# A change to a kernel

A Trainium2 kernel in Tile for eight cores. Each change is traced through the code before it is run; then its result is given, and at the end why.

## The inputs

From the reference program:

~~~python
D_MODEL = 2048
BATCH = 1
SEQ = 1024
DEPTH = 1
CHUNK = 64
D_MIX = D_MODEL
EPS = 1e-6
A_WIDTH = D_MIX // 4
A_GROUPS = 4
A_GDIM = A_WIDTH // A_GROUPS
A_BLOCK = 128
B_HEAD_DIM = 64
B_HEADS = (D_MIX // 2) // B_HEAD_DIM
B_KV_HEADS = 4
B_GQA = B_HEADS // B_KV_HEADS
B_WIDTH = B_HEADS * B_HEAD_DIM
B_KV_WIDTH = B_KV_HEADS * B_HEAD_DIM
WINDOW = 128
WIN_CHUNKS = WINDOW // CHUNK
BAND = WIN_CHUNKS * CHUNK
C_WIDTH = D_MIX - A_WIDTH - B_WIDTH
POOL_SIZES = (2, 4, 8, 16)
C_GROUPS = 4
C_GDIM = C_WIDTH // C_GROUPS
REL_BUCKETS = 32
REL_MAX_DIST = 128
IN_SIZES = (A_WIDTH, A_WIDTH, A_WIDTH,
            B_WIDTH, B_KV_WIDTH, B_KV_WIDTH, B_WIDTH,
            C_WIDTH, C_WIDTH)
D_IN = A_WIDTH * 3 + B_WIDTH * 2 + B_KV_WIDTH * 2 + C_WIDTH * 2
kernel_name = "hybrid_gmlp_swa_pool_streaming_encoder"
_drawn_inputs = setup_float32
def setup_float32(seed: int = 0) -> dict:
    key = jax.random.key(0)
    ks = jax.random.split(key, 13)
    f32 = jnp.float32
    n = lambda k, shape: jax.random.normal(k, shape, dtype=f32)
    return {
        "x": n(ks[0], (BATCH, SEQ, D_MODEL)),
        "norm_g": 1.0 + 0.1 * n(ks[1], (DEPTH, D_MODEL)),
        "w_in": n(ks[2], (DEPTH, D_MODEL, D_IN)) * D_MODEL ** -0.5,
        "a_ln_g": 1.0 + 0.1 * n(ks[3], (DEPTH, A_WIDTH)),
        "a_ln_b": 0.1 * n(ks[4], (DEPTH, A_WIDTH)),
        "a_w_s": n(ks[5], (DEPTH, A_GROUPS, A_BLOCK, A_BLOCK)) * A_BLOCK ** -0.5,
        "a_b_s": 1.0 + 0.1 * n(ks[6], (DEPTH, A_GROUPS, A_BLOCK)),
        "b_sinks": n(ks[7], (DEPTH, B_HEADS)),
        "rel_bias": 0.5 * n(ks[8], (REL_BUCKETS, B_HEADS)),
        "c_w_pool": n(ks[9], (DEPTH, C_GROUPS, C_GDIM, C_GDIM)) * C_GDIM ** -0.5,
        "c_scale": 1.0 + 0.1 * n(ks[10], (DEPTH, C_WIDTH)),
        "w_out": n(ks[11], (DEPTH, D_MIX, D_MODEL)) * D_MIX ** -0.5,
        "final_g": 1.0 + 0.1 * n(ks[12], (D_MODEL,)),
    }
def setup_float32(seed=0):
    import zlib
    import numpy as np
    out = dict(_drawn_inputs(seed))
    spreads = {}
    factors = {'a_ln_g': 3.791,
     'a_ln_b': 3.707,
     'a_b_s': 2.991,
     'b_sinks': 33.159,
     'rel_bias': 3.246,
     'c_scale': 2.752}
    for name, (base, spread) in spreads.items():
        noise = np.random.default_rng([zlib.crc32(name.encode()), seed]).standard_normal(out[name].shape)
        drawn = base * np.exp(spread * noise) if base else spread * noise
        out[name] = __import__('jax').numpy.asarray(drawn.astype(out[name].dtype))
    for name, factor in factors.items():
        out[name] = (out[name] * factor).astype(out[name].dtype)
    return out
def setup_inputs():
    return {k: jnp.asarray(v).astype(jnp.bfloat16) for k, v in setup_float32(0).items()}
~~~

## The kernel

This version passes the check below. Lines that stand in the diff are not repeated here, as marked.

~~~python
import math
import numpy as np
import ml_dtypes
from concourse import mybir, bass
from concourse.libnrt import PhysicalAddress, get_dma_mask_from_physical, logical_to_physical_core_id
bf = mybir.dt.bfloat16
f32 = mybir.dt.float32
ACTF = mybir.ActivationFunctionType
OP = mybir.AluOpType
AX = mybir.AxisListType
EPS = 1e-6
NEG = -1e30
def input_shard_spec():
    q = ("core_b", "hbm")
    return {
        "x": (None, "core_a", q),
        "norm_g": (None, q), "a_ln_g": (None, q), "a_ln_b": (None, q),
        "a_w_s": (None, q, None, None), "a_b_s": (None, q, None),
        "b_sinks": (None, q), "rel_bias": (None, q),
        "c_w_pool": (None, q, None, None), "c_scale": (None, q),
        "w_out": (None, None, q), "final_g": (q,),
    }
def _buckets(rel):
    nb = 16
    ret = (rel > 0).astype(np.int32) * nb
    n = np.abs(rel)
    me = nb // 2
    large = me + (np.log(np.maximum(n, 1).astype(np.float32) / me)
                  / np.float32(math.log(128 / me)) * (nb - me)).astype(np.int32)
    large = np.minimum(large, nb - 1)
    return (ret + np.where(n < me, n, large)).astype(np.int32)
def _tables():
    cb = np.zeros((128, 576), np.float32)
    i = np.arange(128)
    cb[i, i] = 1.0
    d = np.arange(64)
    cb[d, 128 + d] = 0.125
    cb[d, 128 + 64 + d] = 0.125
    cb[64 + d, 256 + d] = 1.0
    cb[64 + d, 256 + 64 + d] = 1.0
    m = np.arange(191)
    cb[_buckets(m - 127), 384 + m] = 1.0
    cb[32, 384 + 191] = 1.0
    pf = np.zeros((8, 32), np.float32)
    mk = np.zeros((8, 128), np.float32)
    for r in range(8):
        h, c = r // 4, r % 4
        w = 2 << c
        pf[r, 0:3] = [c >= 1, c >= 2, c >= 3]
        pf[r, 3] = 1.0 / w
        pf[r, 4] = float(h)
        t = np.arange(1, 17)
        pf[r, 8:24] = (w / np.minimum(t, w)) if h == 0 else 1.0
        if h == 0:
            mk[r, 0:64] = NEG
    return cb, pf, mk
def _peers(arm):
    base = arm.logical - arm.logical % 8
    ph = [logical_to_physical_core_id(base + r, arm.node_id_4, trn_type="TRN2") for r in range(8)]
    return arm.logical % 8, ph
def kernel(tc, ins, outs):
    nc = tc.nc
    V, S, G, T = nc.vector, nc.scalar, nc.gpsimd, nc.tensor
    out = outs[0]
    x, w_in, w_out = ins["x"], ins["w_in"], ins["w_out"]
    cb_np, pf_np, mk_np = _tables()
    cb_d = nc.inline_tensor(cb_np.astype(ml_dtypes.bfloat16), name="ctab")
    pf_d = nc.inline_tensor(pf_np, name="pftab")
    mk_d = nc.inline_tensor(mk_np.astype(ml_dtypes.bfloat16), name="mktab")
    from contextlib import ExitStack
    with ExitStack() as st:
        sb = st.enter_context(tc.sbuf_pool(name="sb", bufs=1))
        wk = st.enter_context(tc.sbuf_pool(name="wk", bufs=2))
        ps = st.enter_context(tc.psum_pool(name="ps", bufs=1))
        dr = st.enter_context(tc.tile_pool(name="dr", bufs=1, space=bass.MemoryType.DRAM))
        cb = sb.tile([128, 576], bf, name="cb")
        ident = cb[:, 0:128]
        selk = cb[:, 128:256]
        selv = cb[:, 256:384]
        oneh = cb[0:33, 384:576]
        vec = sb.tile([32, 128], bf, name="vec")
        xr = sb.tile([128, 4, 512], bf, name="xr")
        def xload(i, eng):
# ... lines 84 to 98 stand in the diff
        dstA = sb.tile([128, 3, 2, 512], bf, name="dstA")
        fin = sb.tile([128, 4, 8, 2, 129], f32, name="fin")
        ssx = sb.tile([128, 8], f32, name="ssx")
        wz = sb.tile([128, 512], bf, name="wz")
        V.memset(wz[:], 0.0)
# ... lines 104 to 121 stand in the diff
                g = r - r % 4
                for src, dst_of_slot, sem in items:
                    dsts = []
                    for k in range(4):
                        if g + k == r:
                            continue
                        pa = PhysicalAddress.from_phys(ph[g + k])
                        slot = (r - (g + k)) % 4 - 1
                        dsts.append(bass.Dst(dst_of_slot(slot), rid=pa.rid, pnc=pa.pnc, write_sem=sem.sem))
                    cc.remote_dma_fused([bass.RemoteDMATransfer(dma_engine_mask=0xFFFF, srcs=[src], dsts=dsts)])
        def gather(src, dst_of_slot, sem, acquire):
            sends([(src, dst_of_slot, sem)])
            cc.wait_inc(sem, 48, acquire=acquire)
        def wload(eng, name, j, width, start, groups=1, stride=0):
            r0 = ((pid + j) % 4) * 512
            t = sb.tile([128, 4, groups * width], bf, name=f"{name}{j}")
            for g in range(groups):
                eng.dma_start(out=t[:, :, g * width:(g + 1) * width], in_=w_in[0, bass.ds(r0, 512), bass.ds(start + g * stride, width)].rearrange("(k p) e -> p k e", p=128))
            return t
        wq, wkv, wva, wuag, wgb, wxgc = [], [], [], [], [], []
        def load1(j, eng):
            wq.append(wload(eng, "wq", j, 256, c * 256 + 1536))
            wgb.append(wload(eng, "wgb", j, 256, c * 256 + 3072))
        load1(0, nc.sync)
        load1(1, nc.scalar)
        ones1 = sb.tile([1, 128], bf, name="ones1")
        V.memset(ones1[:], 1.0)
        nhalf = sb.tile([128, 8], f32, name="nhalf")
        G.memset(nhalf[:], -0.5)
        qbd = []
        for i in range(2):
            t = sb.tile([128, 8, 128], bf, name=f"qbd{i}")
            G.memset(t[:], 0.0)
            qbd.append(t)
        EARLY = {mybir.EngineType.PE, mybir.EngineType.DVE, mybir.EngineType.Activation}
        with tc.manual_schedule(engines=EARLY):
            junk = sb.tile([128, 512], bf, name="junk")
            for b in range(4):
                S.activation(junk[:], xr[:, b, :], ACTF.Square, accum_out=ssx[:, b:b + 1])
            eps = sb.tile([128, 1], f32, name="eps")
            V.memset(eps[:], EPS)
            nc.sync.dma_start(out=cb[:, 128:576], in_=cb_d[:, 128:576])
            relb = sb.tile([33, 4], bf, name="relb")
            nc.sync.dma_start(out=relb[0:32, :], in_=ins["rel_bias"][:, :])
            nc.sync.dma_start(out=relb[32:33, :], in_=ins["b_sinks"][0:1, :])
# ... lines 167 to 174 stand in the diff
                load1(j, nc.sync)
            def wps(shape, dt, name):
                return ps.tile(shape, dt, name=name, tag="w", bufs=3)
            warm = wps([128, 512], f32, "warm")
            for i in range(9):
                T.matmul(warm[:], wz[:, 0:128], wz[:], start=True, stop=True)
            vps = wps([128, 8], bf, "vps")
            vecT = sb.tile([128, 8], f32, name="vecT")
            T.transpose(vps[:, 0:4], vec[0:4, :], ident[0:4, 0:4])
            V.tensor_copy(vecT[:, 0:4], vps[:, 0:4])
            wkeep = ps.tile([128, 256], f32, name="wkeep", tag="hal")
            for k in range(4):
                tp = wps([128, 512], bf, "tp")
                T.matmul(wkeep[:], wz[:, 0:128], wz[:, 0:256], start=True, stop=True)
                for b in range(4):
                    T.transpose(tp[:, 128 * b:128 * b + 128], xr[:, b, k * 128:(k + 1) * 128], ident)
                V.tensor_scalar(xT[:, k, :], tp[:], vecT[:, k:k + 1], None, OP.mult)
            def xpiece(k):
                return (xT[:, k], lambda s: xT[:, 4 + 4 * s + k], cc.sems[k])
            sends([xpiece(0), xpiece(1), (ssx[:], lambda s: dstX[:, s, :], cc.sems[4]), xpiece(2), xpiece(3)])
# ... lines 195 to 214 stand in the diff
                wva.append(wload(nc.sync, "wva", j, 128, c * 128 + 512))
            aw = sb.tile([128, 128], bf, name="aw")
            nc.sync.dma_start(out=aw[:], in_=ins["a_w_s"][0, 0])
            abs_ = sb.tile([1, 128], bf, name="abs_")
            nc.sync.dma_start(out=abs_[:], in_=ins["a_b_s"][0, 0:1, :])
            alb = sb.tile([128, 128], bf, name="alb")
            nc.sync.dma_start(out=alb[:], in_=ins["a_ln_b"][0:1, :].partition_broadcast(128))
            for j in range(4):
                wuag.append(wload(nc.sync, "wuag", j, 128, c * 128, 2, 1024))
            for j in range(4):
                wxgc.append(wload(nc.sync, "wxgc", j, 128, c * 128 + 4096, 2, 512))
            wpl = sb.tile([128, 128], bf, name="wpl")
            nc.sync.dma_start(out=wpl[:], in_=ins["c_w_pool"][0, 0])
            gbc = sb.tile([128, 512], bf, name="gbc")
            nc.sync.dma_start(out=gbc[:], in_=ins["final_g"][None, :].partition_broadcast(128))
            woB, woAC = [], []
            for j in range(4):
                cj = (pid + j) % 4
                t = sb.tile([128, 2, 512], bf, name=f"woB{j}")
                nc.sync.dma_start(out=t[:], in_=w_out[0, bass.ds(cj * 256 + 512, 256), :].rearrange("(k p) e -> p k e", p=128))
                woB.append(t)
            for j in range(4):
                cj = (pid + j) % 4
                t = sb.tile([128, 2, 512], bf, name=f"woAC{j}")
                nc.sync.dma_start(out=t[:, 0, :], in_=w_out[0, bass.ds(cj * 128, 128), :])
                nc.sync.dma_start(out=t[:, 1, :], in_=w_out[0, bass.ds(cj * 128 + 1536, 128), :])
                woAC.append(t)
            def acct(name):
                return ps.tile([128, 512], f32, name=name, tag="acc", bufs=4)
            aq = [acct(f"aq{i}") for i in range(2)]
            agb = [acct(f"agb{i}") for i in range(2)]
            def mm1(k, what="gq"):
                j, kk = k // 4, k % 4
                for ch, at, wt in (("g", agb, wgb), ("q", aq, wq)):
                    if ch in what:
                        for i in range(2):
                            T.matmul(at[i][:], wt[j][:, kk, 128 * i:128 * i + 128], xT[:, k, :], start=k == 0, stop=k == 15)
            for k in range(4):
                mm1(k)
            for k in (4, 8, 12):
                mm1(k)
            vp2 = wps([128, 2], bf, "vp2")
            T.transpose(vp2[:], vec2[:], ident[0:2, 0:2])
            V.tensor_copy(vecT[:, 4:6], vp2[:])
            gln = vecT[:, 4:5]
            csc = vecT[:, 5:6]
            scr = dr.tile([2, 128, 192], bf, name="scr")
            brow = sb.tile([128, 2, 192], bf, name="brow")
            sink = sb.tile([128, 2], f32, name="sink")
            for p in range(2):
                bp = wps([128, 192], f32, "bp")
                for hh in range(2):
                    T.matmul(bp[64 * hh:64 * hh + 64, :], relb[:, 2 * p + hh:2 * p + hh + 1].to_broadcast([33, 64]), oneh, start=True, stop=True)
                V.tensor_copy(brow[:, p, :], bp[:])
                V.tensor_copy(sink[:, p:p + 1], bp[:, 191:192])
            nc.scalar.dma_start(out=scr[:].rearrange("a p m -> p a m"), in_=brow[:])
            bias = sb.tile([128, 2, 128], bf, name="bias")
            sv = scr[:]
            for hh in range(2):
                src = bass.AP(sv.tensor, sv.offset + hh * 64 * 192 + 63, [[191, 64], [128 * 192, 2], [1, 128]])
                nc.scalar.dma_start(out=bias[64 * hh:64 * hh + 64, :, :], in_=src)
            for k in (5, 9, 13, 6):
                mm1(k)
            rt = sb.tile([128, 8], f32, name="rt")
            V.tensor_tensor(rt[:], ssx[:], dstX[:, 0, :], OP.add)
            V.tensor_tensor(rt[:], rt[:], dstX[:, 1, :], OP.add)
            V.tensor_tensor(rt[:], rt[:], dstX[:, 2, :], OP.add)
            V.tensor_scalar(rt[:], rt[:], 1.0 / 2048, EPS, OP.mult, OP.add)
            rtok = sb.tile([128, 8], f32, name="rtok")
# ... lines 284 to 290 stand in the diff
            rps = wps([128, 512], f32, "rps")
            for b in range(4):
                for i in range(2):
                    T.matmul(rps[:, 128 * b:128 * b + 128], rhl[:, i, b:b + 1].to_broadcast([128, 128]), ident, start=i == 0, stop=i == 1)
            S.copy(rb[:, 64:576], rps[:])
            G.tensor_scalar(rh[:], rb[:, 64:576], 0.5, None, OP.mult)
            mm1(10)
            for what in "gq":
# ... lines 299 to 310 stand in the diff
                th = wk.tile([128, 512], bf, name="th")
                S.activation(th[:], gh[:], ACTF.Tanh)
                return gh, th
            def gate2(ght, sg):
                V.scalar_tensor_tensor(sg, ght[1][:], 1.0, ght[0][:], OP.add, OP.mult)
            sgb = sb.tile([128, 2, 512], bf, name="sgb")
# ... lines 317 to 325 stand in the diff
                return s
            def softA(s, p):
                mx = wk.tile([128, 4], f32, name="mx", bufs=4)
                V.reduce_max(mx[:], s[:], AX.X)
                nm = wk.tile([128, 4], f32, name="nm", bufs=4)
                V.tensor_scalar(nm[:], mx[:], sink[:, p:p + 1], -1.0, OP.max, OP.mult)
                den = wk.tile([128, 4], f32, name="den", bufs=4)
                P = wk.tile([128, 4, 128], bf, name="P", bufs=4)
                for n in range(4):
                    S.activation(P[:, n, :], s[:, n, :], ACTF.Exp, bias=nm[:, n:n + 1], accum_out=den[:, n:n + 1])
                es = wk.tile([128, 4], f32, name="es", bufs=4)
                S.activation(es[:], nm[:], ACTF.Exp, bias=sink[:, p:p + 1])
                return P, den, es
            def softB(t, on_act=False):
                P, den, es = t
                V.tensor_tensor(den[:], den[:], es[:], OP.add)
                rd = wk.tile([128, 4], f32, name="rd")
                V.reciprocal(rd[:], den[:])
                for n in range(4):
                    if on_act:
                        S.activation(P[:, n, :], P[:, n, :], ACTF.Copy, scale=rd[:, n:n + 1])
                    else:
                        V.tensor_scalar(P[:, n, :], P[:, n, :], rd[:, n:n + 1], None, OP.mult)
            def ptrans(hf, p, t):
                pt = wps([128, 4, 128], bf, "pt")
                for n in range(4):
                    T.transpose(pt[:, n, :], t[0][:, n, :], ident)
                S.copy(PT[hf][:, :, p, :], pt[:])
            mixB = sb.tile([128, 4, 2, 128], bf, name="mixB")
            def pv(hf):
                for t2 in range(2):
                    tb = 2 * hf + t2
                    y = wps([128, 2, 2, 2, 64], f32, "y")
                    for n2 in range(2):
                        n = 2 * t2 + n2
                        T.matmul(y[:, n2].rearrange("p a b q -> p (a b q)"), vv[:, 4 * hf + n, :],
                                 PT[hf][:, n, :, :].rearrange("p a q -> p (a q)"), start=True, stop=True)
                    for hh in range(2):
                        sl = slice(64 * hh, 64 * hh + 64)
                        V.tensor_tensor(mixB[sl, tb, :, :].rearrange("p a (n q) -> p a n q", q=64),
                                        y[sl, :, :, hh, :].rearrange("p n a q -> p a n q"),
                                        sgb[sl, :, 128 * tb:128 * tb + 128].rearrange("p a (n q) -> p a n q", q=64), OP.mult)
            g0 = gate1(agb[0])
            g1 = gate1(agb[1])
            def qev(i):
                for hh in range(2):
                    sl = slice(64 * hh, 64 * hh + 64)
                    V.tensor_tensor(qbd[i][sl, :, 64 * hh:64 * hh + 64], aq[i][sl, :].rearrange("p (n q) -> p n q", q=64),
                                    rb[sl, 64:576].rearrange("p (n q) -> p n q", q=64), OP.mult)
            qev(0)
            gate2(g0, sgb[:, 0])
# ... lines 377 to 397 stand in the diff
                for k in range(lo, hi):
                    for b in range(4):
                        T.matmul(ava[:, b, :], xT[:, k, 128 * b:128 * b + 128], wva[k // 4][:, k % 4, :], start=k == 0 and b == 0, stop=k == 15, skip_group_check=True)
            vv = sb.tile([128, 8, 128], bf, name="vv")
            def vpt(hf):
                vp = wps([128, 4, 128], f32, "vp")
                for n in range(4):
                    o = 64 * (4 * hf + n)
                    T.matmul(vp[:, n, :], kv[:, o:o + 128], selv, start=True, stop=True)
                V.tensor_copy(vv[:, 4 * hf:4 * hf + 4, :], vp[:])
# ... lines 408 to 433 stand in the diff
                S.activation(vg[:, b, :], ava[:, b, :], ACTF.Gelu, scale=rtok[:, b:b + 1], accum_out=st_own[:, b:b + 1])
            for b in range(4):
                S.activation(junk[:, 0:128], vg[:, b, :], ACTF.Square, accum_out=st_own[:, 4 + b:5 + b])
# ... lines 437 to 451 stand in the diff
            V.tensor_tensor(sa[:], sa[:], dstS[:, 2, :], OP.add)
            V.tensor_scalar(sa[:], sa[:], 1.0 / 512, None, OP.mult)
            va2 = sb.tile([128, 4], f32, name="va2")
            V.tensor_tensor(va2[:], sa[:, 0:4], sa[:, 0:4], OP.mult)
            V.tensor_tensor(va2[:], sa[:, 4:8], va2[:], OP.subtract)
# ... lines 457 to 481 stand in the diff
            ptrans(1, 1, t11)
            s2 = sb.tile([128, 528], f32, name="s2", tag="sB")
            V.scalar_tensor_tensor(s2[:, 3:528], s1[:, 1:526], pf[:, 0:1], s1[:, 3:528], OP.mult, OP.add)
            s3 = sb.tile([128, 528], f32, name="s3", tag="sA")
            V.scalar_tensor_tensor(s3[:, 7:528], s2[:, 3:524], pf[:, 1:2], s2[:, 7:528], OP.mult, OP.add)
            s4 = sb.tile([128, 528], f32, name="s4", tag="sB")
            V.scalar_tensor_tensor(s4[:, 15:528], s3[:, 7:520], pf[:, 2:3], s3[:, 15:528], OP.mult, OP.add)
            V.tensor_tensor(s4[:, 16:32], s4[:, 16:32], pf[:, 8:24], OP.mult)
            pooled = sb.tile([128, 512], bf, name="pooled")
            V.scalar_tensor_tensor(pooled[:], s4[:, 16:528], pf[:, 3:4], x0[:, 16:528], OP.mult, OP.subtract)
            ug = sb.tile([128, 512], bf, name="ug")
            S.activation(ug[:], us[:], ACTF.Gelu)
            vn = sb.tile([128, 4, 128], bf, name="vn")
            nb = sb.tile([128, 4], f32, name="nb")
            V.scalar_tensor_tensor(nb[:], sa[:, 0:4], -1.0, lr[:], OP.mult, OP.mult)
            for b in range(4):
                S.activation(vn[:, b, :], vg[:, b, :], ACTF.Identity, scale=lr[:, b:b + 1], bias=nb[:, b:b + 1])
# ... lines 499 to 507 stand in the diff
            V.scalar_tensor_tensor(ych[:], yc[:], csc, g2[0][:], OP.mult, OP.mult)
            V.scalar_tensor_tensor(mixA[:, 1, :], g2[1][:], 1.0, ych[:], OP.add, OP.mult)
            gather(mixA[:, 1], lambda s: dstA[:, s, 1], cc.sems[8], [dstA[:, :, 1]])
            aga = acct("a2")
            half(aga, wuag, 128, 0, 8)
            ya = wps([128, 4, 128], f32, "ya")
            for b in range(4):
                T.matmul(ya[:, b, :], vn[:, b, :], awT[:], start=True, stop=True)
            z = sb.tile([128, 4, 128], bf, name="z")
            V.scalar_tensor_tensor(z[:], ya[:], gln, atab[:].unsqueeze(1).to_broadcast([128, 4, 128]), OP.mult, OP.add)
            zu = sb.tile([128, 512], bf, name="zu")
            V.tensor_tensor(zu[:], z[:].rearrange("p a b -> p (a b)"), ug[:], OP.mult)
            half(aga, wuag, 128, 8, 16)
            g3 = gate1(aga)
            V.tensor_tensor(zu[:], zu[:], g3[0][:], OP.mult)
            V.scalar_tensor_tensor(mixA[:, 0, :], g3[1][:], 1.0, zu[:], OP.add, OP.mult)
            gather(mixA[:, 0], lambda s: dstA[:, s, 0], cc.sems[9], [dstA[:, :, 0]])
            acc = {}
            def mmo(a, lhs, rhs, e, start, stop):
                T.matmul(a, lhs, rhs[:, e * 256:e * 256 + 256] if e is not None else rhs, start=start, stop=stop)
            def outB(tb, e=None):
                if e is None:
                    acc[tb] = acct("ao")
                a = acc[tb][:] if e is None else acc[tb][e][:]
                for j in range(4):
                    for p in range(2):
                        lhs = mixB[:, tb, p, :] if j == 0 else dstB[:, j - 1, tb, p, :]
                        mmo(a, lhs, woB[j][:, p, :], e, j == 0 and p == 0, False)
            def outA(tb, p, e=None):
                a = acc[tb][:] if e is None else acc[tb][e][:]
                tsl = slice(128 * tb, 128 * tb + 128)
                for j in range(4):
# ... lines 540 to 546 stand in the diff
                    sq, at = o[:, 0, 128:129], lambda rk: fin[:, tb, rk]
                else:
                    cs = slice(256 * e, 256 * e + 256)
                    a, xs, gs, n, o = acc[tb][e][:], xr[:, tb, cs], gbc[:, cs], 256, fin[:, tb, 0, e]
                    ob = o[:, 0:128].bitcast(bf)
                    sq, at = o[:, 128:129], lambda rk: fin[:, tb, rk, e]
                r = wk.tile([128, n], f32, name="r")
                V.tensor_tensor(r[:], a, xs, OP.add)
                S.activation(junk[:, 0:n], r[:], ACTF.Square, accum_out=sq)
                rv, gv = r[:], gs
# ... lines 557 to 585 stand in the diff
            outA(0, 1)
            outA(0, 0)
            done(0)
# ... lines 589 to 600 stand in the diff
            for e in range(2):
                outB(3, e)
# ... lines 603 to 607 stand in the diff
~~~

## The check

Each version is built for the chip and then run in the instruction-level simulator with its race detector on. The run must end, and the outputs must be finite and agree with the reference within bounds. A version can fail by a data race, a semaphore race, a deadlock, NaN or inf, wrong values, a read of memory that it has not written, or a refusal by the build. The simulator fills memory that was never written with NaN and refuses most reads of bytes that still belong to an earlier tile. Tile gives a tile its slot at its first write; tiles of one tag take their slots in the order in which the code first writes them, while other ready work may be reordered; a deadlock over slots is found when the kernel is built.

## Change 1, to the kernel above

~~~diff
--- before.py
+++ after.py
@@ -84,15 +84,14 @@
             eng.dma_start(out=xr[:, :, 256 * i:256 * i + 256], in_=x[0, :, 256 * i:256 * i + 256].rearrange("(t p) d -> p t d", p=128))
         xload(0, nc.sync)
         nc.scalar.dma_start(out=cb[:, 0:128], in_=cb_d[:, 0:128])
-        nc.scalar.dma_start(out=vec[0:4, :], in_=ins["norm_g"][0].rearrange("(k p) -> k p", p=128))
+        nc.sync.dma_start(out=vec[0:4, :], in_=ins["norm_g"][0].rearrange("(k p) -> k p", p=128))
         xload(1, nc.sync)
         pid = nc.partition_id()
         pid_sp = nc.sync.partition_id()
         c = pid % 4
         xT = sb.tile([128, 16, 512], bf, name="xT")
-        hx = sb.tile([128, 4, 64], bf, name="hx")
-        halo = sb.tile([128, 16, 64], bf, name="halo")
-        rth = sb.tile([128, 1], f32, name="rth")
+        kv = sb.tile([128, 576], bf, name="kv")
+        x0 = sb.tile([128, 528], f32, name="x0")
         dstX = sb.tile([128, 3, 8], f32, name="dstX")
         dstS = sb.tile([128, 3, 8], f32, name="dstS")
         dstB = sb.tile([128, 3, 4, 2, 128], bf, name="dstB")
@@ -104,18 +103,12 @@
         V.memset(ssx[:], 0.0)
         wjunk = sb.tile([128, 8], bf, name="wjunk")
         S.activation(wjunk[:], wz[:, 0:8], ACTF.Gelu)
-        V.memset(fin[:, 0], 0.0)
-        V.memset(fin[:, 1, 0:4], 0.0)
-        V.memset(rth[:], 0.0)
-        G.memset(halo[:], 0.0)
-        G.memset(fin[:, 2], 0.0)
-        G.memset(fin[:, 3, 0:2], 0.0)
-        for t in (fin[:, 1, 4:8], fin[:, 3, 2:5], fin[:, 3, 5:8]):
-            t = t.rearrange("p a b c -> p (a b c)")
-            S.activation(t, wz[:, 0:1].to_broadcast([128, t.shape[1]]), ACTF.Copy)
+        G.memset(kv[:, 0:64], 0.0)
+        G.memset(x0[:, 0:16], 0.0)
+        G.memset(fin[:, 0, 1, 0, 0:1], 0.0)
         cc = st.enter_context(tc.collective(
             replica_groups=[list(range(8))],
-            shared_outs=[xT[:, 4:16], halo[:], rth[:], dstX[:], dstS[:], dstB[:], dstA[:], fin[:]], sems=17))
+            shared_outs=[xT[:, 4:16], kv[:, 0:64], x0[:, 0:16], dstX[:], dstS[:], dstB[:], dstA[:], fin[:, 0, 1, 0, 0:1]], sems=20))
         def sends(items):
             for arm in tc.SwitchCoreId([mybir.EngineType.Pool], n=256):
                 r, ph = _peers(arm)
@@ -167,8 +160,8 @@
             vec2 = sb.tile([2, 128], bf, name="vec2")
             nc.sync.dma_start(out=vec2[0:1, :], in_=ins["a_ln_g"][0:1, :])
             nc.sync.dma_start(out=vec2[1:2, :], in_=ins["c_scale"][0:1, :])
-            mk = sb.tile([1, 128], bf, name="mk")
-            nc.sync.dma_start(out=mk[:], in_=mk_d[bass.ds(pid, 1), :])
+            mk = sb.tile([128, 128], bf, name="mk")
+            nc.sync.dma_start(out=mk[:], in_=mk_d[bass.ds(pid, 1), :].partition_broadcast(128))
             pf = sb.tile([128, 32], f32, name="pf")
             nc.sync.dma_start(out=pf[:], in_=pf_d[bass.ds(pid, 1), :].partition_broadcast(128))
             for j in range(2, 4):
@@ -195,20 +188,23 @@
             for k in range(4):
                 cc.wait_inc(cc.sems[k], 48, acquire=[xT[:, 4 + k], xT[:, 8 + k], xT[:, 12 + k]])
             cc.wait_inc(cc.sems[4], 48, acquire=[dstX[:]])
-            def to_die1(src, dst_at, sem, targets):
+            for tb in range(4):
+                t = fin[:, tb, 1:8].rearrange("p a b c -> p (a b c)")
+                if tb < 2:
+                    V.memset(t, 0.0)
+                else:
+                    S.activation(t, wz[:, 0:1].to_broadcast([128, t.shape[1]]), ACTF.Copy)
+            def to_die1(src, dst, sem):
                 for arm in tc.SwitchCoreId([mybir.EngineType.Pool], n=256):
                     r, ph = _peers(arm)
                     if r >= 4:
-                        cc.wait_inc(sem, 8 * (4 if len(targets(0)) == 4 else 1), acquire=[dst_at(None)])
+                        cc.wait_inc(sem, 8, acquire=[dst])
                         continue
-                    for k in targets(r):
-                        pa = PhysicalAddress.from_phys(ph[4 + k])
-                        m = get_dma_mask_from_physical(ph[r], ph[4 + k])
-                        assert bin(m).count("1") == 8
-                        cc.remote_dma_fused([bass.RemoteDMATransfer(dma_engine_mask=m, srcs=[src], dsts=[
-                            bass.Dst(dst_at((r - k) % 4), rid=pa.rid, pnc=pa.pnc, write_sem=sem.sem)])])
-            G.tensor_copy(hx[:], xT[:, 0:4, 448:512])
-            to_die1(hx[:], lambda j: halo[:] if j is None else halo[:, 4 * j:4 * j + 4], cc.sems[15], lambda r: range(4))
+                    pa = PhysicalAddress.from_phys(ph[4 + r])
+                    m = get_dma_mask_from_physical(ph[r], ph[4 + r])
+                    assert bin(m).count("1") == 8
+                    cc.remote_dma_fused([bass.RemoteDMATransfer(dma_engine_mask=m, srcs=[src], dsts=[
+                        bass.Dst(dst, rid=pa.rid, pnc=pa.pnc, write_sem=sem.sem)])])
             for j in range(4):
                 wkv.append(wload(nc.sync, "wkv", j, 64, c * 64 + 2560, 2, 256))
             for j in range(4):
@@ -284,7 +280,6 @@
             G.tensor_tensor(rtok[:], rt[:], nhalf[:], OP.pow)
             rb = sb.tile([128, 576], f32, name="rb")
             rh = sb.tile([128, 512], f32, name="rh")
-            to_die1(rtok[:, 3:4], lambda j: rth[:], cc.sems[16], lambda r: [r])
             rhl = sb.tile([128, 2, 8], bf, name="rhl")
             V.tensor_copy(rhl[:, 0, :], rtok[:])
             V.tensor_tensor(rhl[:, 1, :], rtok[:], rhl[:, 0, :], OP.subtract)
@@ -299,12 +294,10 @@
                 for k in (14, 7, 11, 15):
                     mm1(k, what)
         with tc.manual_schedule(engines=EARLY):
-            def half(a, wt, off, lo, hi, extra=None):
+            def half(a, wt, off, lo, hi):
                 for k in range(lo, hi):
                     w = wt[k // 4][:, k % 4, off:off + 128]
                     T.matmul(a[:], w, xT[:, k, :], start=k == 0, stop=k == 15)
-                    if extra is not None:
-                        T.matmul(extra[:], w, halo[:, k, 48:64], start=k == 0, stop=k == 15)
             def gate1(a):
                 gh = wk.tile([128, 512], bf, name="gh")
                 V.tensor_tensor(gh[:], a[:], rh[:], OP.mult)
@@ -317,9 +310,10 @@
             PT = [sb.tile([128, 4, 2, 128], bf, name=f"PT{hf}") for hf in range(2)]
             def logits(hf, p):
                 s = wps([128, 4, 128], f32, "s")
-                T.matmul(s[:], ident, bias[:, p, :].unsqueeze(1).to_broadcast([128, 4, 128]), start=True, stop=False, skip_group_check=True)
-                if hf == 0:
-                    T.matmul(s[:, 0, :], ones1[:], mk[:], start=False, stop=False, skip_group_check=True)
+                o = 1 - hf
+                if o:
+                    T.matmul(s[:, 0, :], ident, bias0[:, p, :], start=True, stop=False, skip_group_check=True)
+                T.matmul(s[:, o:], ident, bias[:, p, :].unsqueeze(1).to_broadcast([128, 4 - o, 128]), start=not o, stop=False, skip_group_check=True)
                 for n in range(4):
                     cn = 4 * hf + n
                     T.matmul(s[:, n, :], qbd[p][:, cn, :], k2[:, 64 * cn:64 * cn + 128], start=False, stop=n == 3, skip_group_check=True)
@@ -377,21 +371,17 @@
             qev(1)
             gate2(g1, sgb[:, 1])
             akv = acct("a2")
-            hkv = ps.tile([128, 64], f32, name="hkv", tag="hal")
             for k in range(16):
-                w = wkv[k // 4][:, k % 4, :]
-                T.matmul(akv[:], w, xT[:, k, :], start=k == 0, stop=k == 15)
-                T.matmul(hkv[:], w, halo[:, k, :], start=k == 0, stop=k == 15)
-            rh2 = sb.tile([128, 2], bf, name="rh2")
-            V.tensor_copy(rh2[:, 0:1], rth[:])
-            V.tensor_tensor(rh2[:, 1:2], rth[:], rh2[:, 0:1], OP.subtract)
-            rps2 = wps([128, 64], f32, "rps2")
-            for i in range(2):
-                T.matmul(rps2[:], rh2[64:128, i:i + 1].to_broadcast([64, 128]), ident[64:128, 64:128], start=i == 0, stop=i == 1)
-            S.copy(rb[:, 0:64], rps2[:])
-            kv = sb.tile([128, 576], bf, name="kv")
-            V.tensor_tensor(kv[:, 0:64], hkv[:], rb[:, 0:64], OP.mult)
+                T.matmul(akv[:], wkv[k // 4][:, k % 4, :], xT[:, k, :], start=k == 0, stop=k == 15)
             V.tensor_tensor(kv[:, 64:576], akv[:], rb[:, 64:576], OP.mult)
+            to_die1(kv[:, 512:576], kv[:, 0:64], cc.sems[18])
+            bias0 = sb.tile([128, 2, 128], bf, name="bias0")
+            V.tensor_tensor(bias0[:], bias[:], mk[:].unsqueeze(1).to_broadcast([128, 2, 128]), OP.add)
+            awp = wps([128, 128], bf, "awp")
+            T.transpose(awp[:], aw[:], ident)
+            awT = sb.tile([128, 128], bf, name="awT")
+            V.tensor_copy(awT[:], awp[:])
+            V.memset(awT[64:128, 0:64], 0.0)
             ava_ = acct("a2")
             ava = ava_[:].rearrange("p (b e) -> p b e", b=4)
             def va(lo, hi):
@@ -408,26 +398,19 @@
             va(0, 8)
             k2 = sb.tile([128, 576], bf, name="k2")
             kp = wps([128, 512], f32, "kp")
-            T.matmul(kp[:], selk, kv[:, 0:512], start=True, stop=True)
-            S.copy(k2[:, 0:512], kp[:])
-            kp2 = wps([128, 64], f32, "kp2")
-            T.matmul(kp2[:], selk, kv[:, 512:576], start=True, stop=True)
-            S.copy(k2[:, 512:576], kp2[:])
-            vpt(0)
-            va(8, 11)
+            T.matmul(kp[:], selk, kv[:, 64:576], start=True, stop=True)
+            S.copy(k2[:, 64:576], kp[:])
             vpt(1)
-            awp = wps([128, 128], bf, "awp")
-            T.transpose(awp[:], aw[:], ident)
-            awT = sb.tile([128, 128], bf, name="awT")
-            V.tensor_copy(awT[:], awp[:])
-            V.memset(awT[64:128, 0:64], 0.0)
-            va(11, 14)
             tab = wps([128, 128], f32, "tab")
             T.matmul(tab[:], alb[:], awT[:], start=True, stop=False)
             T.matmul(tab[:], ones1[:], abs_[:], start=False, stop=True)
             atab = sb.tile([128, 128], f32, name="atab")
             V.tensor_copy(atab[:], tab[:])
-            va(14, 16)
+            va(8, 16)
+            kp2 = wps([128, 64], f32, "kp2")
+            T.matmul(kp2[:], selk, kv[:, 0:64], start=True, stop=True)
+            S.copy(k2[:, 0:64], kp2[:])
+            vpt(0)
             vg = sb.tile([128, 4, 128], bf, name="vg")
             st_own = sb.tile([128, 8], f32, name="st_own")
             for b in range(4):
@@ -437,15 +420,17 @@
             gather(st_own[:], lambda s: dstS[:, s, :], cc.sems[5], [dstS[:]])
             s00 = logits(0, 0)
             t00 = softA(s00, 0)
-            au = acct("a2")
-            half(au, wuag, 0, 0, 8)
+            axc = acct("a2")
+            half(axc, wxgc, 0, 0, 8)
             s01 = logits(0, 1)
             t01 = softA(s01, 1)
             softB(t00)
-            half(au, wuag, 0, 8, 16)
+            half(axc, wxgc, 0, 8, 16)
             s10 = logits(1, 0)
+            V.tensor_tensor(x0[:, 16:528], axc[:], rb[:, 64:576], OP.mult)
             t10 = softA(s10, 0)
             softB(t01)
+            to_die1(x0[:, 512:528], x0[:, 0:16], cc.sems[19])
             sa = sb.tile([128, 8], f32, name="sa")
             V.tensor_tensor(sa[:], st_own[:], dstS[:, 0, :], OP.add)
             V.tensor_tensor(sa[:], sa[:], dstS[:, 1, :], OP.add)
@@ -457,25 +442,21 @@
             V.tensor_scalar(va2[:], va2[:], 0.0, EPS, OP.max, OP.add)
             lr = sb.tile([128, 4], f32, name="lr")
             G.tensor_tensor(lr[:], va2[:], nhalf[:, 0:4], OP.pow)
-            us = sb.tile([128, 512], bf, name="us")
-            V.tensor_tensor(us[:], au[:], rb[:, 64:576], OP.mult)
-            hxc = ps.tile([128, 16], f32, name="hxc", tag="hal")
-            axc = acct("a2")
-            half(axc, wxgc, 0, 0, 8, hxc)
+            s1 = sb.tile([128, 528], f32, name="s1", tag="sA")
+            G.tensor_tensor(s1[:, 1:528], x0[:, 1:528], x0[:, 0:527], OP.add)
+            au = acct("a2")
+            half(au, wuag, 0, 0, 8)
             ptrans(0, 0, t00)
             ptrans(0, 1, t01)
             s11 = logits(1, 1)
             t11 = softA(s11, 1)
             softB(t10, True)
-            half(axc, wxgc, 0, 8, 16, hxc)
-            x0 = sb.tile([128, 528], f32, name="x0")
-            V.scalar_tensor_tensor(x0[:, 0:16], hxc[:], pf[:, 4:5], rb[:, 48:64], OP.mult, OP.mult)
-            V.tensor_tensor(x0[:, 16:528], axc[:], rb[:, 64:576], OP.mult)
+            half(au, wuag, 0, 8, 16)
+            us = sb.tile([128, 512], bf, name="us")
+            V.tensor_tensor(us[:], au[:], rb[:, 64:576], OP.mult)
             pv(0)
             gather(mixB[:, 0:2], lambda s: dstB[:, s, 0:2], cc.sems[6], [dstB[:, :, 0:2]])
             softB(t11, True)
-            s1 = sb.tile([128, 528], f32, name="s1", tag="sA")
-            G.tensor_tensor(s1[:, 1:528], x0[:, 1:528], x0[:, 0:527], OP.add)
             agc = acct("a2")
             half(agc, wxgc, 128, 0, 8)
             ptrans(1, 0, t10)
@@ -499,9 +480,9 @@
             half(agc, wxgc, 128, 8, 12)
             pv(1)
             gather(mixB[:, 2:4], lambda s: dstB[:, s, 2:4], cc.sems[7], [dstB[:, :, 2:4]])
+            half(agc, wxgc, 128, 12, 16)
             yc = wps([128, 512], f32, "yc")
             T.matmul(yc[:], wpl[:], pooled[:], start=True, stop=True)
-            half(agc, wxgc, 128, 12, 16)
             mixA = sb.tile([128, 2, 512], bf, name="mixA")
             g2 = gate1(agc)
             ych = sb.tile([128, 512], bf, name="ych")
@@ -540,7 +521,6 @@
                     lhs = mixA[:, p, tsl] if j == 0 else dstA[:, j - 1, p, tsl]
                     mmo(a, lhs, woAC[j][:, p, :], e, False, j == 3 and p == 0)
             def done(tb, e=None):
-                sem = cc.sems[10 + tb + (1 if e else 0)]
                 if e is None:
                     a, xs, gs, n, o = acc[tb][:], xr[:, tb, :], gbc[:], 512, fin[:, tb, 0]
                     ob = o[:, :, 0:128].bitcast(bf)
@@ -557,29 +537,30 @@
                 if e is None:
                     rv, gv = rv.rearrange("p (a b) -> p a b", a=2), gv.rearrange("p (a b) -> p a b", a=2)
                 V.tensor_tensor(ob, rv, gv, OP.mult)
+                times = 1 if e is None else 2
                 for arm in tc.SwitchCoreId([mybir.EngineType.Pool], n=256):
                     rk, ph = _peers(arm)
                     if rk == 0:
-                        cc.wait_inc(sem, 3 * 16 + 4 * 8, acquire=[fin[:, tb, 1:8] if e is None else fin[:, tb, 1:8, e]])
+                        if e != 0:
+                            cc.wait_inc(cc.sems[10 + 2 * tb], times * 3 * 16, acquire=[fin[:, tb, 1:4]])
+                            cc.wait_inc(cc.sems[11 + 2 * tb], times * 4 * 8, acquire=[fin[:, tb, 4:8]])
                         continue
                     pa = PhysicalAddress.from_phys(ph[0])
                     m = get_dma_mask_from_physical(ph[rk], ph[0])
                     cc.remote_dma_fused([bass.RemoteDMATransfer(
                         dma_engine_mask=m, srcs=[o],
-                        dsts=[bass.Dst(at(rk), rid=pa.rid, pnc=pa.pnc, write_sem=sem.sem)])])
-            def tail(tb, on_act):
-                fs = wk.tile([128, 2], f32, name="fs")
-                V.tensor_reduce(fs[:], fin[:, tb, :, :, 128:129].rearrange("p (h c) a o -> p h (c a o)", h=2), AX.X, OP.add)
+                        dsts=[bass.Dst(at(rk), rid=pa.rid, pnc=pa.pnc, write_sem=cc.sems[10 + 2 * tb + rk // 4].sem)])])
+            def tail(tb, hh):
+                fs = wk.tile([128, 1], f32, name="fs", bufs=4)
+                f = fin[:, tb, 4 * hh:4 * hh + 4]
+                V.tensor_reduce(fs[:], f[:, :, :, 128:129].rearrange("p c a o -> p (c a o)"), AX.X, OP.add)
                 S.activation(fs[:], fs[:], ACTF.Sqrt, scale=1.0 / 2048, bias=eps[:])
                 V.reciprocal(fs[:], fs[:])
-                for hh in range(2):
-                    y = fin[:, tb, 4 * hh:4 * hh + 4, :, 0:128].rearrange("p c a e -> p (c a) e").bitcast(bf)
-                    if hh and on_act:
-                        S.activation(y, y, ACTF.Copy, scale=fs[:, hh:hh + 1])
-                    else:
-                        V.tensor_scalar(y, y, fs[:, hh:hh + 1], None, OP.mult)
-                    with tc.If(pid_sp == 0):
-                        nc.sync.dma_start(out=out[0, 512 * hh + 128 * tb:512 * hh + 128 * tb + 128, :].rearrange("p (a b) -> p a b", a=8), in_=y)
+                y = f[:, :, :, 0:128].rearrange("p c a e -> p (c a) e").bitcast(bf)
+                V.tensor_scalar(y, y, fs[:], None, OP.mult)
+                with tc.If(pid_sp == 0):
+                    t0 = 512 * hh + 128 * tb
+                    nc.sync.dma_start(out=out[0, t0:t0 + 128, :].rearrange("p (a b) -> p a b", a=8), in_=y)
             S.activation(wjunk[:], wz[:, 0:8], ACTF.Sqrt)
             outB(0)
             outB(1)
@@ -589,12 +570,14 @@
             outA(1, 1)
             outA(1, 0)
             done(1)
+            tail(0, 0)
+            tail(0, 1)
+            tail(1, 0)
             outB(2)
-            tail(0, True)
             outA(2, 1)
             outA(2, 0)
             done(2)
-            tail(1, True)
+            tail(1, 1)
             acc[3] = [acct(f"ao3{e}") for e in range(2)]
             for e in range(2):
                 acc[3][e] = acc[3][e][:, 0:256]
@@ -603,5 +586,8 @@
                 outA(3, 1, e)
                 outA(3, 0, e)
                 done(3, e)
-            tail(2, False)
-            tail(3, False)
+                if e == 0:
+                    tail(2, 0)
+            tail(2, 1)
+            tail(3, 0)
+            tail(3, 1)
~~~

### Trace

1. Hunks in order.
- Line 84: `vec` moves to the sync queue. `hx`, `halo`, `rth` go. `kv` [128,576] bf16 and `x0` [128,528] f32 are created early.
- Line 104: all memsets of `fin`, `halo`, `rth` go. New memsets cover `kv[:, 0:64]`, `x0[:, 0:16]` and one column of `fin`. `shared_outs` changes and `sems` becomes 20.
- Line 167: `mk` is broadcast to 128 partitions.
- Line 195: `fin[:, tb, 1:8]` is filled per tb; `to_die1` becomes one send.
- Lines 284, 299, 317: the `rth` send goes, `half` loses `extra`, and `logits` uses `bias0` for block 0.
- Lines 377 to 457: the kv and x0 halos are sent after projection; `axc` and `au` swap.
- Line 499: `yc` moves after the last part of `agc`.
- Lines 540 to 603: semaphores are split by die; `tail` takes one half at a time.

2. Halo of keys and values. Does every core have `kv[:, 0:64]` before `kp2`? Cores 0 to 3 have `G.memset(kv[:, 0:64], 0.0)`. Cores 4 to 7 take it through `cc.wait_inc(sem, 8, acquire=[dst])` on sem 18; the sender's mask is asserted to have 8 engines. The source `kv[:, 512:576]` is written by `V.tensor_tensor(kv[:, 64:576], ...)` just before. On die 0 the zeros are masked, because `bias0` adds `mk`, which holds NEG in its first 64 columns when h is 0.

3. Column ranges. `kp` takes `kv[:, 64:576]`, 512 fp32 columns, one bank exactly. `vpt(1)` reads offsets 256 to 448 plus 128, so up to 576; `vpt(0)` reads 0 to 320, and stands after the halo's wait. `logits(1, p)` reads `k2` from 256, while `logits(0, p)` reads from 0, which `S.copy(k2[:, 0:64], kp2[:])` writes first.

4. PSUM bits in `logits`. With hf = 0, o = 1: `s[:, 0, :]` has `start=True`, then `s[:, 1:]` has `start=False`. Would the second add onto old data? The Trainium skill's PSUM page says that a first matmul clears the written bits of the whole bank on its quadrants, and that a write with a clear bit overwrites. All 128 partitions are written, so blocks 1 to 3 overwrite and the q·k matmuls add. With hf = 1, o = 0 covers all four blocks with `start=True`. Sound.

5. `x0`. `x0[:, 16:528]` is written from `axc`, and the last 16 columns are sent with sem 19. `s1` reads `x0[:, 0:527]` after that exchange in the code. Die 0 reads its memset zeros, which replaces the factor `pf[:, 4:5]`.

6. Slots and space. Tag `acc` goes agb0, agb1, aq0, aq1, akv, ava, axc, au, agc, aga and then the `ao` tiles over four slots. `axc` takes the slot of aq0 after `qev(0)`, and `au` that of aq1 after `qev(1)`; both readers come earlier in the code. Banks are 4 for `acc`, 3 for `w` and 1 for `hal`, eight in all. SBUF falls, with `halo` (2048 bytes) and `hx` gone and `mk` unchanged in bytes per partition.

7. Semaphores at the end. `10 + 2 * tb + rk // 4` runs from 10 to 17; with 18 and 19 the twenty are used once each, but for 16 and 17, on which both halves of tb = 3 send. For tb = 3, `times` = 2, and core 0 waits only at e = 1 for 96 and 64, so no partial count is waited for on a shared semaphore. Nothing collides here.

8. The late fill of `fin` on core 0 against remote writes. Is there an order? The DVE fills (tb 0, 1) stand before the write of `kv`. The ACT fills (tb 2, 3) stand before `S.copy(rb[:, 64:576], rps[:])`, on which `kv` depends. Core 0's later gathers depend on these, and cores 1 to 3 need those gathers before `done`. On die 1, core 4 needs core 0's kv halo for mixB, and cores 5 to 7 need core 4's mixB. The chain holds for every writer.

9. What the new fill covers. `fin` is [128, 4, 8, 2, 129]. The old code filled `fin[:, 0]`, `fin[:, 1, 0:4]`, `fin[:, 1, 4:8]`, `fin[:, 2]` and all of `fin[:, 3]`, index 0 of the third axis included. The new loop fills `fin[:, tb, 1:8]`, and the extra memset only `fin[:, 0, 1, 0, 0:1]`. So slot 0, `fin[:, tb, 0]`, depends on `done` alone. Does `done` write all of it?

10. `done(0)`, e None: `o` is `fin[:, tb, 0]`, shape [128, 2, 129]. `ob = o[:, :, 0:128].bitcast(bf)` gets its 512 bf16 values from the multiply. `sq` is `o[:, 0, 128:129]`, written by the Square's `accum_out`. The word `o[:, 1, 128:129]` gets no write. The skipped lines around `done` are all in the diff, so no hidden line fills it. The same holds for `done(1)` and `done(2)`.
With e = 0 and e = 1 for tb = 3, `o = fin[:, 3, 0, e]` and `sq` is its word 128, so both halves are written there.

11. Who reads that word? `remote_dma_fused` with `srcs=[o]` sends it from cores 1 to 7 into core 0. On core 0, `tail(0, 0)` reduces `f[:, :, :, 128:129]` with f = `fin[:, 0, 0:4]`, which includes `[0, 0, 1, 128]`. Could some earlier data make this word zero? `fin` sits in pool `sb` with one buffer under its own tag and is never filled there, so the simulator's NaN fill stands.

12. Consequence. The sum over eight words contains NaN on every partition. `S.activation(fs[:], ..., ACTF.Sqrt, ...)` keeps it, `V.reciprocal` keeps it, and `V.tensor_scalar(y, y, fs[:], ...)` spreads it over whole rows of the output. The received slots 1 to 7 carry the same NaN in word `[1, 128]`, so `tail(0, 1)` is hit as well.

13. Remaining places. `tail` uses `fs` with four buffers and reads after core 0's acquires of `fin[:, tb, 1:4]` and `fin[:, tb, 4:8]`. `yc` and the rest of `agc` merely trade places on TensorE. No new access there lacks a writer.

14. Weighing. The halo exchange, banks, slots and semaphore counts trace soundly. One fault is certain on every schedule: the statistics word of half 1 in slot 0 lost its zero fill for tb 0, 1 and 2. It is an unwritten word, and since the simulator fills such memory with NaN, the expected symptom is NaN in the row sums and the output. A report as a read of unwritten memory is the near alternative.

Verdict before the run: it produces NaN or inf (chance of passing: 4 in 100).

### Result

The version read memory that it had not written, or went out of bounds.

~~~text
concourse.bass_interp.WorkerFailure: Worker process crashed during simulation: 2 (exit code 1), 3 (exit code 1), 4 (exit code 1), 5 (exit code 1), 6 (exit code 1), 8 (exit code 1)
Worker 2 raised RuntimeError: Attempt to read data for sbuf tensor fin_128 (id: 16) accessed memory that's partially uninitialized
(The other workers' errors are in this exception's `raised`, and on stderr.)
~~~

## Trying a fix

Steps 9 to 11 found it: `srcs=[o]` in `done(0)` reads slot 0 of `fin` with `[:, 0, 0, 1, 128]` unwritten, so worker 2 names `fin_128` as partially uninitialized. The same word is missing for tb 1 and 2; the per-tb fill must include slot 0.

~~~diff
--- before.py
+++ after.py
@@ -190,5 +190,5 @@
             cc.wait_inc(cc.sems[4], 48, acquire=[dstX[:]])
             for tb in range(4):
-                t = fin[:, tb, 1:8].rearrange("p a b c -> p (a b c)")
+                t = fin[:, tb].rearrange("p a b c -> p (a b c)")
                 if tb < 2:
                     V.memset(t, 0.0)
~~~

The fill now covers 2064 fp32 elements per tb, slot 0 included, and stands before every `done`, so words 128 of both halves are defined when sent or summed. No tile, slot or semaphore count changes. Slot 0 receives no remote write, so the longer fill adds no remote pair. What remains is the order of the late fill against remote writes into slots 1 to 7, which step 8 traced as a chain, and any fault that the crash hid. Chance of passing: 86 in 100.

The patched version passed the check.

The pass confirms that slot 0 lacked a fill; the patched version was not run on a chip. The patch cures the fault and gives up only the narrower fill: it also zeroes words that `done` overwrites, and all of slot 0 for tb 3, which needed none. "the per-tb fill must include slot 0" is too strong: a separate fill of the unwritten words would do. That the send made the failing read is likely; the message names no instruction.

## Why change 1 failed

That this read of `fin`, with never-written bytes in it, is refused comes from the message. Before the change, `V.memset(fin[:, 0], 0.0)`, `V.memset(fin[:, 1, 0:4], 0.0)` and `G.memset(fin[:, 2], 0.0)` protected these words. Zero is a cure, since each is an addend in the sum of `tail`. On a chip, by the code, whatever SBUF held would enter that sum, and where it is not zero it would scale the rows wrongly (not run).

The trace in hindsight. The cause was right, but the predicted form of the failure was not. Steps 9 to 11 decided it. Step 14 is false in "the expected symptom is NaN in the row sums and the output": the checker refused the read itself, which that step named only as "the near alternative". Step 12 is false with it in "The sum over eight words contains NaN on every partition" and in "The received slots 1 to 7 carry the same NaN", and so is the verdict "it produces NaN or inf": the run stopped with the read error and shows no such sum or arrival. Step 13 is too wide in "No new access there lacks a writer": the rewritten sum in `tail`, which it lists, reads the unwritten word of step 11. The pass of the patched version, which only widens one fill, supports steps 2 to 8 on the halo exchange, written bits, counts and the order of the late fill in the simulator, and that the slots suffice. No second fault showed.

To carry over. When a change narrows the zero fills of a buffer that is later sent whole or summed, list for each slot every word that the producers write, and check that each remaining word that is read still has a fill. Expect the first read of such a word, be it a `remote_dma_fused` send or a `V.tensor_reduce` sum, to be refused before any NaN reaches the output.
